# A change to a kernel

A Trainium2 kernel in raw Bass. Each change is traced through the code before it is run; then its result is given, and at the end why.

## The inputs

From the reference program:

~~~python
D_MODEL = 1024
BATCH = 1
SEQ = 2048
DEPTH = 1
CTX_LEN = 256
GRID_W = 64
CONV_WIDTH = 512
HGRN_WIDTH = 512
MIX_WIDTH = CONV_WIDTH + HGRN_WIDTH
HGRN_HEAD_DIM = 128
HGRN_HEADS = HGRN_WIDTH // HGRN_HEAD_DIM
CONV_K = 31
CONV_PAD = (CONV_K - 1) // 2
CHUNK = 64
N_EXPERTS = 16
EXPERT_FF = D_MODEL
CAPACITY_FACTOR = 2
N_MOD = 6
EPS = 1e-6
OFF_CONV_A = 0
OFF_CONV_B = OFF_CONV_A + CONV_WIDTH
OFF_Q = OFF_CONV_B + CONV_WIDTH
OFF_I = OFF_Q + HGRN_WIDTH
OFF_FF = OFF_I + HGRN_WIDTH
OFF_FB = OFF_FF + HGRN_WIDTH
OFF_G = OFF_FB + HGRN_WIDTH
IN_COLS = OFF_G + HGRN_WIDTH
kernel_name = 'hymba_conformer_hgrn2_ecmoe_dit'
_drawn_inputs = setup_inputs
def setup_inputs(seed: int = 0) -> dict:
    key = jax.random.key(seed)
    ks = jax.random.split(key, 21)
    f32 = jnp.float32
    def nrm(k, shape, scale):
        return jax.random.normal(k, shape, f32) * scale
    return {
        'x': nrm(ks[0], (BATCH, SEQ, D_MODEL), 1.0),
        'c': nrm(ks[1], (BATCH, D_MODEL), 1.0),
        'ctx': nrm(ks[2], (BATCH, CTX_LEN, D_MODEL), 1.0),
        'c_ctx': nrm(ks[3], (D_MODEL,), 1.0),
        'ada_w': nrm(ks[4], (DEPTH, D_MODEL, N_MOD * D_MODEL), D_MODEL ** -0.5),
        'ada_b': nrm(ks[5], (DEPTH, N_MOD * D_MODEL), 0.02),
        'norm1_g': 1.0 + nrm(ks[6], (DEPTH, D_MODEL), 0.02),
        'w_in': nrm(ks[7], (DEPTH, D_MODEL, IN_COLS), D_MODEL ** -0.5),
        'conv_taps': nrm(ks[8], (DEPTH, CONV_K, CONV_WIDTH), CONV_K ** -0.5),
        'conv_bias': nrm(ks[9], (DEPTH, CONV_WIDTH), 0.02),
        'conv_ln_g': 1.0 + nrm(ks[10], (DEPTH, CONV_WIDTH), 0.02),
        'conv_ln_b': nrm(ks[11], (DEPTH, CONV_WIDTH), 0.02),
        'hgrn_lb_logits': nrm(ks[12], (DEPTH + 1, 2, HGRN_WIDTH), 0.5),
        'hgrn_norm_g': 1.0 + nrm(ks[13], (DEPTH, HGRN_WIDTH), 0.02),
        'w_out': nrm(ks[14], (DEPTH, MIX_WIDTH, D_MODEL), MIX_WIDTH ** -0.5),
        'norm2_g': 1.0 + nrm(ks[15], (DEPTH, D_MODEL), 0.02),
        'router_w': nrm(ks[16], (DEPTH, D_MODEL, N_EXPERTS), D_MODEL ** -0.5),
        'w_gate': nrm(ks[17], (DEPTH, N_EXPERTS, D_MODEL, EXPERT_FF), D_MODEL ** -0.5),
        'w_up': nrm(ks[18], (DEPTH, N_EXPERTS, D_MODEL, EXPERT_FF), D_MODEL ** -0.5),
        'w_down': nrm(ks[19], (DEPTH, N_EXPERTS, EXPERT_FF, D_MODEL), EXPERT_FF ** -0.5),
        'final_g': 1.0 + nrm(ks[20], (D_MODEL,), 0.02),
    }
def setup_inputs(seed=0):
    import zlib
    import numpy as np
    out = dict(_drawn_inputs(seed))
    spreads = {}
    factors = {'ctx': 6.908,
     'c_ctx': 5.569,
     'norm1_g': 2.703,
     'conv_bias': 16.882,
     'conv_ln_g': 34.736,
     'conv_ln_b': 38.463,
     'hgrn_norm_g': 13.742,
     'final_g': 8.747,
     'norm2_g': 8.0}
    for name, (base, spread) in spreads.items():
        noise = np.random.default_rng([zlib.crc32(name.encode()), seed]).standard_normal(out[name].shape)
        drawn = base * np.exp(spread * noise) if base else spread * noise
        out[name] = __import__('jax').numpy.asarray(drawn.astype(out[name].dtype))
    for name, factor in factors.items():
        out[name] = (out[name] * factor).astype(out[name].dtype)
    return out
~~~

## The kernel

This version passes the check below. Parts that the changes do not touch are left out, as marked.

~~~python
from contextlib import ExitStack
import concourse.bass as bass
from concourse import mybir
F32 = mybir.dt.float32
BF16 = mybir.dt.bfloat16
I32 = mybir.dt.int32
U32 = mybir.dt.uint32
ACT = mybir.ActivationFunctionType
ALU = mybir.AluOpType
AX = mybir.AxisListType
P = 128
D = 1024
KD = D // P
T = 2048
TC = 256
NT = T // P
SEG = 512
# ... lines 18 to 26 left out
NE = 16
# ... lines 28 to 32 left out
class Mem:
    def __init__(self, nc, ctx):
        self.nc, self.ctx = nc, ctx
    def sb(self, name, shape, dt=F32):
        return self.ctx.enter_context(self.nc.sbuf_tensor(name, shape, dt))
    def ps(self, name, shape, dt=F32):
        return self.ctx.enter_context(self.nc.psum_tensor(name, shape, dt))
    def sem(self, name):
        return self.nc.alloc_semaphore(name)
    def sems(self, name, n):
        return [self.sem(f"{name}{i}") for i in range(n)]
def wait(engine, sem, value):
    if not (isinstance(value, int) and value <= 0):
        engine.wait_ge(sem, value)
def peeled(engine, n, one):
    one(0)
    with engine.Fori(1, n) as i:
        one(i)
# ... lines 51 to 55 left out
        last = nc.tensor.matmul(out, ll, rh, start=False, stop=(k == n - 1))
    return last
def modulate_stage(nc, K, I, scr):
    NCH = 12
    groups = [(0, 2)] + [(2 + 4 * s, 4) for s in range(NSEG)]
    with nc.cleanup_on_exit(), ExitStack() as ctx:
# ... lines 62 to 76 left out
        junk = m.sb("junk", [P, D])
        ss = m.sb("ss", [P, 5, 4])
# ... lines 79 to 92 left out
        with nc.Block() as block:
            @block.sync
            def _(sp):
# ... lines 96 to 120 left out
            def _(pool):
                with nc.allow_non_contiguous_dma(reason="1024 single norm weights into columns"):
                    pool.dma_start(n1c[:], I["norm1_g"][0].rearrange("(k p) -> p k", p=P)).then_inc(col_in, 16)
                pool.dma_start(n2r[:], I["norm2_g"][0].partition_broadcast(P)).then_inc(n2_in, 16)
                for n in range(4, NCH):
                    pool.wait_ge(mod_sb, n + 1)
                    pool.dma_start(scr["modrows"][n - 4:n - 3, :], rows[0:1, n % 2, :]).then_inc(row_out[n % 2], 16)
                for s in range(2):
                    pool.wait_ge(row_out[s], 16 * (NCH - 4) // 2)
            @block.scalar
            def _(act):
                act.wait_ge(c_in, 32)
                nc.scalar.activation(cth[:], cc[:], ACT.Tanh, scale=0.5).then_inc(c_th, 1)
                def square(g, j):
# ... lines 135 to 141 left out
                    if j == n - 1:
                        act.wait_ge(ss_ok, t0 + n)
                        act.wait_ge(K["const_ok"], K["n_const"])
                        nc.scalar.activation(ss[:, g, 0:n], ss[:, g, 0:n], ACT.Sqrt, bias=K["eps"][:, 0:1],
                                             scale=1.0 / D).then_inc(std_ok, 1)
                for j in range(groups[0][1]):
                    square(0, j)
                for g, (t0, n) in enumerate(groups):
# ... lines 150 to 152 left out
                    for k in range(KD):
                        q = g * KD + k
                        act.wait_ge(tp_ps, q + 1)
                        nc.scalar.activation(K["hhi"][:, k, t0 * P:(t0 + n) * P], pt[q % 4][:, 0:n * P], ACT.Identity,
                                             bias=modc[:, k, s:s + 1], scale=A1[:, k, s:s + 1]).then_inc(hi_ok, 1)
# ... lines 158 to 160 left out
            def _(dve):
# ... lines 162 to 226 left out
            def _(pe):
# ... lines 228 to 265 left out
def conv_stage(nc, K, I, scr):
# ... lines 267 to 275 left out
    with nc.cleanup_on_exit(), ExitStack() as ctx:
        m = Mem(nc, ctx)
        wst = m.sb("wst", [P, 4, KD, P])
        whi = m.sb("whi", [P, 8, KD, P], BF16)
        wlo = m.sb("wlo", [P, 8, KD, P], BF16)
# ... lines 281 to 288 left out
        rs = m.sb("rs", [P, 2, SEG])
# ... lines 290 to 299 left out
        w_in, w_hi, w_lo = m.sems("cw_in", 4), m.sem("cw_hi"), m.sem("cw_lo")
# ... lines 301 to 303 left out
        y_ok, yh_ok, t_ok, o_ok, mh_ok, ml_ok = (m.sem("y_ok"), m.sem("yh_ok"), m.sem("t_ok"), m.sem("o_ok"),
# ... lines 305 to 309 left out
        with nc.Block() as block:
            @block.sync
            def _(sp):
                for s, (col, _) in enumerate(SLAB):
                    if s >= 4:
                        sp.wait_ge(w_lo, s - 3)
                    sp.dma_start(wst[:, s % 4], wv[:, :, col:col + P]).then_inc(w_in[s % 4], 16)
                for n in range(NSEG):
                    for c in range(NCT):
                        q = n * NCT + c
                        sp.wait_ge(ml_ok, q + 1)
                        for part, buf in ((0, mh), (1, ml)):
                            dst = scr["mixed"][4 * n:4 * n + 4, :, part, c, :]
                            sp.dma_start(dst.rearrange("t p j -> p t j"),
                                         buf[:, q % 2, :].rearrange("p (t j) -> p t j", j=P)).then_inc(m_out[q % 2], 16)
                for s in range(2):
                    sp.wait_ge(m_out[s], 32 * (NSEG * NCT // 2))
            @block.gpsimd
            def _(pool):
                with nc.allow_non_contiguous_dma(reason="per-channel constants into columns"):
                    for c in range(NCT):
                        pool.dma_start(taps[:, c, :], I["conv_taps"][0, :, c * P:(c + 1) * P].rearrange("k p -> p k"))\
                            .then_inc(par_in, 16)
                    pool.dma_start(cb[:], I["conv_bias"][0].rearrange("(c p) -> p c", p=P)).then_inc(par_in, 16)
                    pool.dma_start(lg[:, 0, :], I["conv_ln_g"][0].rearrange("(c p) -> p c", p=P)).then_inc(par_in, 16)
                    pool.dma_start(lg[:, 1, :], I["conv_ln_b"][0].rearrange("(c p) -> p c", p=P)).then_inc(par_in, 16)
                for j in range(JOBS):
                    pool.wait_ge(job_ok, j + 1)
                    if j < JV:
                        dst = scr["v"][:, :, j, :].rearrange("h p d -> p h d")
                        src = jb[:, j % 2].rearrange("p (h d) -> p h d", h=HEADS)
                    else:
                        what, r = ("q", j - JV) if j < JV + HEADS * NSEG else ("g", j - JV - HEADS * NSEG)
                        dst = scr[what][r // NSEG, :, r % NSEG * SEG:(r % NSEG + 1) * SEG]
                        src = jb[:, j % 2]
                    pool.dma_start(dst, src).then_inc(job_out[j % 2], 16)
                for i in range(2):
                    pool.wait_ge(job_out[i], 16 * (JOBS // 2))
            @block.scalar
            def _(act):
# ... lines 350 to 383 left out
                for n in range(NSEG):
# ... lines 385 to 404 left out
                    for c in range(NCT):
# ... lines 406 to 410 left out
                        nc.scalar.activation(y[:, q % 2], sl, ACT.Identity, bias=lg[:, 1, c:c + 1],
                                             scale=lg[:, 0, c:c + 1]).then_inc(yh_ok, 1)
# ... lines 413 to 423 left out
            def _(dve):
# ... lines 425 to 505 left out
            def _(pe):
# ... lines 507 to 565 left out
def heads_stage(nc, K, I, scr):
# ... lines 567 to 595 left out
    with nc.cleanup_on_exit(), ExitStack() as ctx:
        m = Mem(nc, ctx)
        wst = m.sb("hwst", [P, 2, KD, P])
        whi = m.sb("hwhi", [P, 2, KD, P], BF16)
        wlo = m.sb("hwlo", [P, 2, KD, P], BF16)
# ... lines 601 to 634 left out
        w_in, w_hi, w_lo = m.sems("hw_in", 2), m.sem("hw_hi"), m.sem("hw_lo")
# ... lines 636 to 644 left out
        y_ok, tg_ok, sg_ok, hm_ok, hmh_ok, hml_ok = (m.sem("hy_ok"), m.sem("tg_ok"), m.sem("sg_ok"), m.sem("hm_ok"),
# ... lines 646 to 655 left out
        with nc.Block() as block:
            @block.sync
            def _(sp):
# ... lines 659 to 685 left out
                def one(h, prev, nxt):
                    if prev:
                        store(h - 1)
                    wait(sp, sg_ok, h * NSEG)
                    sp.dma_start(gT[:], scr["g"][bass.ds(h, 1)].rearrange("h p t -> p (h t)")).then_inc(g_in, 16)
                    if nxt:
                        load(h + 1)
# ... lines 693 to 697 left out
            def _(pool):
# ... lines 699 to 751 left out
                def one(h, prev, nxt):
                    for i in range(NU):
                        if nxt or i + 1 < NU:
                            decay_k(h, i + 1)
                        if prev and 2 <= i < 2 + NSEG:
                            normed(h - 1, i - 2)
                        if nxt or i + 2 < NU:
                            keep(h, i + 2)
                        if prev and 3 <= i < 3 + NSEG:
                            low(h - 1, i - 3)
# ... lines 762 to 768 left out
            def _(act):
# ... lines 770 to 831 left out
                def one(h, prev, nxt):
                    for i in range(NU):
                        if prev and 3 <= i < 3 + NSEG:
                            cast(h - 1, i - 3)
                        if prev and i in (1, 2):
                            squares(h - 1, 2 * i - 2)
                            squares(h - 1, 2 * i - 1)
                        if nxt or i + 1 < NU:
                            exps(h, i + 1)
                        if prev and i in (1, 2):
                            deviation(h - 1, 2 * i - 2)
                        if nxt or i + 1 < NU:
                            turn(h, i + 1)
                        if nxt or i + 2 < NU:
                            gate(h, i + 2)
                            logs(h, i + 2)
                        if prev and i in (1, 2):
                            deviation(h - 1, 2 * i - 1)
                        if prev and 1 <= i < 1 + NSEG:
                            half_tanh(h - 1, i - 1)
                        if nxt and i in (7, 8):
                            split(h + 1, i - 7)
# ... lines 854 to 864 left out
            def _(dve):
# ... lines 866 to 986 left out
                def one(h, prev, nxt):
# ... lines 988 to 1023 left out
            def _(pe):
# ... lines 1025 to 1102 left out
                def one(h, prev, nxt):
                    for i in range(NU):
                        updates(h, i)
                        if prev and i in (1, 2):
                            mean(h - 1, 2 * i - 2)
                        project_and_output(h, i, prev, nxt, 0, 2 * KD)
                        if prev and i in (1, 2):
                            mean(h - 1, 2 * i - 1)
                        if nxt or i + 1 < NU:
                            scores(h, i + 1)
                        project_and_output(h, i, prev, nxt, 2 * KD, 3 * KD)
# ... lines 1114 to 1118 left out
def outproj_stage(nc, K, I, scr):
    with nc.cleanup_on_exit(), ExitStack() as ctx:
        m = Mem(nc, ctx)
        wst = m.sb("owst", [P, 2, KD, SEG])
        whi = m.sb("owhi", [P, KD, D], BF16)
        wlo = m.sb("owlo", [P, KD, D], BF16)
# ... lines 1125 to 1130 left out
        junk = m.sb("ojunk", [P, D])
        st = m.sb("st", [P, 2, 4])
# ... lines 1133 to 1144 left out
        w_in, w_hi, w_lo, r_in = m.sems("ow_in", 4), m.sem("ow_hi"), m.sem("ow_lo"), m.sem("or_in")
# ... lines 1146 to 1149 left out
        hi_ok, lo_ok, tp_ps, tp_ok, lg_ps, mx_ok, ex_ok, ri_ok, pr_ok, pt_ps, pt_ok = (
            m.sems("ohi", 2), m.sems("olo", 2), m.sems("otp", 2), m.sems("otc", 2), m.sems("olg", 2), m.sems("omx", 2),
            m.sems("oex", 2), m.sems("ori", 2), m.sems("opr", 2), m.sems("oppt", 2), m.sems("optc", 2))
        x1_out, row_out = m.sems("x1_out", 2), m.sems("orow_out", 2)
# ... lines 1154 to 1168 left out
        with nc.Block() as block:
            @block.sync
            def _(sp):
# ... lines 1172 to 1175 left out
                for w in range(4):
                    c, ks = piece(w)
                    sp.dma_start(wst[:, c, ks], wv[:, ks, c * SEG:(c + 1) * SEG]).then_inc(w_in[w], 16)
# ... lines 1179 to 1181 left out
                sp.dma_start(rw[:], I["router_w"][0].rearrange("(k p) e -> p k e", p=P)).then_inc(r_in, 16)
                for j, r in enumerate((0, 2, 1)):
                    sp.dma_start(mrow[:, j], scr["modrows"][2 * r:2 * r + 2, :].rearrange("a n -> (a n)")
                                 .partition_broadcast(P)).then_inc(r_in, 16)
                def load_x(t, p, n):
                    wait(sp, x1_ok[p], n)
                    sp.dma_start(xt[:, p], tile_rows(I["x"][0], t)).then_inc(x_in[p], 16)
                def store_x1(t, p, n):
                    wait(sp, x1_ok[p], n + 1)
                    sp.dma_start(tile_rows(scr["y"], t), x1[:, p]).then_inc(x1_out[p], 16)
                def store_row(t, p, n):
                    wait(sp, pr_ok[p], n + 1)
                    wait(sp, lo_ok[p], n + 1)
                    sp.dma_start(tile_rows(scr["rows"], t), row32[:, p]).then_inc(row_out[p], 16)
# ... lines 1196 to 1213 left out
                wait(sp, pt_ok[0], NT // 2)
                wait(sp, pt_ok[1], NT // 2)
                sp.dma_start(scr["pT"], pT[:]).then_inc(pT_out, 16)
                for s in range(2):
                    wait(sp, x1_out[s], 16 * NT // 2)
                    wait(sp, row_out[s], 16 * NT // 2)
                wait(sp, pT_out, 16)
            @block.gpsimd
            def _(pool):
                wait(pool, r_in, 64)
                def front(t, p, n):
                    wait(pool, x_in[p], n * 16 + 16)
                    wait(pool, t1_ok[p], n + 1)
                    wait(pool, x1_out[p], n * 16)
                    wait(pool, hn_ok[p], n)
                    nc.gpsimd.tensor_tensor(x1[:, p], xt[:, p], t1[:, p], ALU.add).then_inc(x1_ok[p], 1)
                    wait(pool, hn_ok[p], n + 1)
                    nc.gpsimd.tensor_tensor(h2[:, p], h2[:, p], mrow[:, 2], ALU.add).then_inc(h2_ok[p], 1)
                steps(pool, lambda t, p, n, have: front(t, p, n) if have[0] else None)
            @block.scalar
            def _(act):
                for w in range(4):
                    c, ks = piece(w)
                    wait(act, w_in[w], 16)
                    nc.scalar.activation(whi[:, ks, c * SEG:(c + 1) * SEG], wst[:, c, ks], ACT.Copy).then_inc(w_hi, 1)
                def front(t, p, n):
                    wait(act, x1_ok[p], n + 1)
                    nc.scalar.activation(junk[:], x1[:, p], ACT.Square, accum_out=st[:, p, 0:1]).then_inc(ss_ok[p], 1)
# ... lines 1242 to 1246 left out
                    nc.scalar.activation(row[:, p, 0:D], h2[:, p], ACT.Copy).then_inc(hi_ok[p], 1)
# ... lines 1248 to 1264 left out
            def _(dve):
                for w in range(4):
                    c, ks = piece(w)
                    wait(dve, w_hi, w + 1)
                    nc.vector.tensor_tensor(wlo[:, ks, c * SEG:(c + 1) * SEG], wst[:, c, ks],
                                            whi[:, ks, c * SEG:(c + 1) * SEG], ALU.subtract).then_inc(w_lo, 1)
# ... lines 1271 to 1276 left out
                def front(t, p, n):
                    wait(dve, sd_ok[p], n + 1)
                    nc.vector.reciprocal(st[:, p, 2:3], st[:, p, 1:2]).then_inc(rs_ok[p], 1)
# ... lines 1280 to 1285 left out
                    nc.vector.tensor_tensor(row[:, p, D:2 * D], h2[:, p], row[:, p, 0:D], ALU.subtract).then_inc(lo_ok[p], 1)
                def route(t, p, n):
# ... lines 1288 to 1290 left out
                    nc.vector.reciprocal(nm[:, p, 2:3], nm[:, p, 1:2]).then_inc(ri_ok[p], 1)
# ... lines 1292 to 1294 left out
                def collect(t, p, n):
                    wait(dve, pt_ps[p], n + 1)
                    nc.vector.tensor_copy(pT[:, bass.ds(t * P, P)], ppt).then_inc(pt_ok[p], 1)
# ... lines 1298 to 1308 left out
            def _(pe):
                def project(p, n, c):
                    if isinstance(n, int) and n == 0:
                        wait(pe, w_lo, 2 * c + 2)
# ... lines 1313 to 1352 left out
class ExpertWeights:
# ... lines 1354 to 1359 left out
    def __init__(self, m, I):
        self.mats = [I["w_gate"], I["w_up"], I["w_gate"], I["w_up"], I["w_down"], I["w_down"]]
        self.st = m.sb("mwst", [P, self.NS, KD, self.FH])
        self.hi = m.sb("mwhi", [P, self.NB, KD, self.FH], BF16)
        self.lo = m.sb("mwlo", [P, self.NB, KD, self.FH], BF16)
        self.loaded, self.hi_ok, self.lo_ok = m.sems("mw_in", self.NS), m.sem("mw_hi"), m.sems("mw_lo", self.NS)
    def load(self, sp, e, b):
        src = self.mats[b][0, bass.ds(e, 1), :, :].rearrange("e (k p) n -> p (e k) n", p=P)
        c = self.HALF_OF[b] * self.FH
        sp.dma_start(self.st[:, b % self.NS], src[:, :, c:c + self.FH]).then_inc(self.loaded[b % self.NS], 16)
    def half(self, r):
        return r // 2, slice(r % 2 * KD // 2, (r % 2 + 1) * KD // 2)
def topk_stage(nc, K, I, scr, EW):
# ... lines 1373 to 1375 left out
    with nc.cleanup_on_exit(), ExitStack() as ctx:
# ... lines 1377 to 1386 left out
        before = m.sb("before", [P, P])
# ... lines 1388 to 1403 left out
        with nc.Block() as block:
            @block.scalar
            def _(act):
                for r in range(EW.HEAD_START):
                    b, ks = EW.half(r)
                    act.wait_ge(EW.loaded[b], 16)
                    nc.scalar.activation(EW.hi[:, b, ks], EW.st[:, b, ks], ACT.Copy).then_inc(EW.hi_ok, 1)
            @block.sync
            def _(sp):
                sp.dma_start(pr[:], scr["pT"].rearrange("e (c w) -> (e c) w", w=W)).then_inc(p_in, 16)
                for b in range(EW.NS):
                    EW.load(sp, 0, b)
            @block.gpsimd
            def _(pool):
# ... lines 1418 to 1425 left out
                nc.gpsimd.affine_select(out=sv, in_=sv, compare_op=ALU.is_ge, fill=0.0, base=0,
                                        pattern=[[-NCK, NE], [0, NCK]], channel_multiplier=1).then_inc(cst, 1)
                pool.wait_ge(cst, 5)
                nc.gpsimd.affine_select(out=sv, in_=sv, compare_op=ALU.is_ge, fill=0.0, base=NCK - 1,
                                        pattern=[[NCK, NE], [0, NCK]], channel_multiplier=-1).then_inc(cst, 1)
# ... lines 1431 to 1433 left out
                for r in range(EW.HEAD_START - 1):
                    b, ks = EW.half(r)
                    pool.wait_ge(EW.hi_ok, r + 1)
                    nc.gpsimd.tensor_tensor(EW.lo[:, b, ks], EW.st[:, b, ks], EW.hi[:, b, ks], ALU.subtract)\
                        .then_inc(EW.lo_ok[b], 1)
            @block.vector
            def _(dve):
# ... lines 1441 to 1443 left out
                for b in range(STEPS):
# ... lines 1445 to 1449 left out
                    for j in range(3):
# ... lines 1451 to 1453 left out
                        nc.vector.tensor_scalar(tmp[:, j], pr[:], cand[:, p, j:j + 1], None, ALU.is_ge, ALU.add,
                                                accum_out=cnt3[:, p, j:j + 1]).then_inc(cnt_ok, 1)
# ... lines 1456 to 1467 left out
                nc.vector.tensor_tensor_scan(cg[:], onesw[:], gt[:], 0.0, ALU.mult, ALU.add).then_inc(ve, 1)
                nc.vector.tensor_tensor_scan(ce[:], onesw[:], eq[:], 0.0, ALU.mult, ALU.add).then_inc(ve, 1)
# ... lines 1470 to 1472 left out
                nc.vector.tensor_scalar(cg[:], cg[:], base[:, 0:1], None, ALU.add).then_inc(ve, 1)
                nc.vector.tensor_scalar(ce[:], ce[:], base[:, 1:2], base[:, 2:3], ALU.add, ALU.add).then_inc(ve, 1)
# ... lines 1475 to 1479 left out
                nc.vector.tensor_tensor(gt[:], gt[:], eq[:], ALU.add).then_inc(ve, 1)
                dve.wait_ge(ve, 9)
                nc.vector.tensor_scalar(gt[:], gt[:], -(NOT_A_SLOT + 1.0), NOT_A_SLOT, ALU.mult, ALU.add).then_inc(ve, 1)
                nc.vector.tensor_tensor(cg[:], cg[:], ce[:], ALU.add).then_inc(ve, 1)
                dve.wait_ge(ve, 11)
                nc.vector.tensor_tensor(slot[:], cg[:], gt[:], ALU.add).then_inc(slo, 1)
                dve.wait_ge(trp, 1)
                for half in range(2):
                    nc.vector.tensor_copy(sT[:, :, :, half], ptr[:, half, :].rearrange("p (e c) -> p e c", c=NCK))\
# ... lines 1489 to 1492 left out
                nc.vector.scalar_tensor_tensor(K["place"][:], hi[:].rearrange("p e c h -> p e (c h)"), -float(P),
                                               sT[:].rearrange("p e c h -> p e (c h)"), ALU.mult, ALU.add).then_inc(ve, 1)
                hv = hi[:].rearrange("p e c h -> p e (c h)")
                tv = tcol[:].rearrange("p c h -> p (c h)").unsqueeze(1).broadcast_to([P, NE, NT])
# ... lines 1497 to 1499 left out
                nc.vector.tensor_scalar(R[:, :, :, 0], R[:, :, :, 2], -1.0, pcol[:, 0:1], ALU.mult, ALU.add).then_inc(ve, 1)
                nc.vector.scalar_tensor_tensor(R[:, :, :, 1], R[:, :, :, 3], -1.0, tv, ALU.mult, ALU.add).then_inc(ve, 1)
            @block.tensor
            def _(pe):
                pe.wait_ge(cst, 7)
                for b in range(STEPS):
                    p = b % 2
                    pe.wait_ge(cnt_ok, 3 * b + 3)
                    nc.tensor.matmul(pc[:, 4 * p:4 * p + 3], same[:], cnt3[:, p], start=True, stop=True).then_inc(tot, 1)
                pe.wait_ge(fin, 2)
                nc.tensor.matmul(pc2[:, 0:2], before[:], cnt[:], start=True, stop=True)
                nc.tensor.matmul(pc2[:, 2:3], same[:], cnt[:, 0:1], start=True, stop=True).then_inc(ofs, 1)
                pe.wait_ge(slo, 1)
# ... lines 1513 to 1519 stand in the diff
        m = Mem(nc, ctx)
        rows32 = m.sb("mrows", [P, 2, ROWW], I32)
        rows = rows32[:].bitcast(BF16)
# ... lines 1523 to 1529 left out
        ysb = m.sb("ysb", [P, 2, D])
        g2 = m.sb("g2", [P, D])
        oneh = m.sb("oneh", [P, NT, P], BF16)
        Re = m.sb("Re", [P, NT, 4], BF16)
        iot = m.sb("iot", [P, P])
        idf = m.sb("idf", [P, 4])
        idn = m.sb("idn", [P, 2], I32)
# ... lines 1537 to 1542 stand in the diff
        ptx = [m.ps(f"ptx{i}", [P, 4, CAP], BF16) for i in range(2)]
        g2_in, iot_ok, fl_ok = m.sem("g2_in"), m.sem("iot_ok"), m.sem("fl_ok")
        oh_ok, id_ps, idf_ok, id_ok, idc_ok, gt_ok = (m.sem("oh_ok"), m.sem("id_ps"), m.sem("idf_ok"), m.sem("id_ok"),
                                                      m.sem("idc_ok"), m.sem("gt_ok"))
        got, tx_ps, tx_ok = m.sem("got"), m.sem("tx_ps"), m.sem("tx_ok")
# ... lines 1548 to 1557 stand in the diff
                def one(e):
                    for b in range(NB):
                        if b < NS and isinstance(e, int) and e == 0:
                            continue
                        if b == NS and isinstance(e, int) and e == 0:
                            wait(sp, got, 32)
# ... lines 1564 to 1569 stand in the diff
                    .then_inc(g2_in, 16)
                nc.gpsimd.memset(pflag[:], 0.0).then_inc(fl_ok, 1)
                wait(pool, fl_ok, 1)
                nc.gpsimd.iota(iot[:], [[1, P]], base=0, channel_multiplier=0,
                               allow_small_or_imprecise_dtypes=True).then_inc(iot_ok, 1)
                def carrier():
                    nc.gpsimd.tensor_tensor(pflag[:], pflag[:], pflag[:], ALU.mult).then_inc(fl_ok, 1)
                def prep(e, first=False):
                    wait(pool, fl_ok, 1 if first else e * 3 - 1)
                    wait(pool, id_ok, e + 1)
                    wait(pool, tx_ps, e * 4)
                    wait(pool, gt_ok, e)
                    carrier()
                    for s in range(2):
                        pool.indirect_dma_start(out=rows32[:, s, :], out_offset=None, in_=scr["rows"],
                                                in_offset=bass.IndirectOffsetOnAxis(ap=idn[:, s:s + 1], axis=0))\
                            .then_inc(got, 16)
                def body(e, nxt):
                    if nxt:
                        prep(e + 1)
                    wait(pool, put, e * 32)
                    for s in range(2):
                        wait(pool, y_ok, e * 4 + 2 * s + 2)
                        wait(pool, fl_ok, e * 3 + s + (3 if nxt else 2))
# ... lines 1594 to 1601 stand in the diff
                    wait(act, tx_ps, e * 4 + 2 * j + 1)
                    wait(act, gu_ps, e * 8)
                    nc.scalar.activation(xhi[:, 4 * j:4 * j + 4, :], ptx[0][:], ACT.Copy).then_inc(tx_ok, 1)
                def split(e, r):
                    e, (b, ks) = e + r // HALVES, EW.half(r % HALVES)
                    wait(act, w_in[b % NS], e * 32 + 16 * (b // NS) + 16)
                    if b < 2:
                        if not (isinstance(e, int) and e == 0):
                            wait(act, gu_ps, e * 8 - 4)
                    elif b < 4:
                        wait(act, gu_ps, e * 8)
                    else:
                        wait(act, d_ps, e * 4)
                    nc.scalar.activation(whi[:, b, ks], wst[:, b % NS, ks], ACT.Copy).then_inc(w_hi, 1)
                def hidden(e, j, nxt):
                    wait(act, gu_ps, e * 8 + j + 1)
# ... lines 1618 to 1621 left out
                    nc.scalar.activation(thb[:, j % 2], pgu[j % 2][:, 0, :], ACT.Tanh, scale=0.5).then_inc(mth_ok, 1)
                    if nxt or HEAD_START + j < HALVES:
                        split(e, HEAD_START + j)
# ... lines 1625 to 1638 stand in the diff
                experts(act, prep0, body)
            @block.vector
            def _(dve):
                wait(dve, iot_ok, 1)
                def token_list(e):
                    wait(dve, id_ps, e)
                    nc.vector.tensor_tensor(oneh[:], iot[:].unsqueeze(1).broadcast_to([P, NT, P]),
                                            K["place"][:, bass.ds(e, 1), :].rearrange("p e t -> p (e t)").unsqueeze(2)
                                            .broadcast_to([P, NT, P]), ALU.is_equal).then_inc(oh_ok, 1)
                    nc.vector.tensor_copy(Re[:], K["R"][:, bass.ds(e, 1), :, :].rearrange("p e t j -> p (e t) j"))\
                        .then_inc(oh_ok, 1)
                def numbers(e):
# ... lines 1651 to 1654 left out
                    wait(dve, idc_ok, e)
                    f2 = idf[:].rearrange("p (s a) -> p s a", a=2)
                    nc.vector.scalar_tensor_tensor(idn[:], f2[:, :, 1], float(P), f2[:, :, 0], ALU.mult, ALU.add)\
                        .then_inc(id_ok, 1)
                def turn(e, j):
                    wait(dve, tx_ps, e * 4 + 2 * j + 2)
                    wait(dve, gu_ps, e * 8)
                    nc.vector.tensor_copy(xlo[:, 4 * j:4 * j + 4, :], ptx[1][:]).then_inc(tx_ok, 1)
                def split(e, r):
                    e, (b, ks) = e + r // HALVES, EW.half(r % HALVES)
                    wait(dve, w_hi, e * HALVES + r % HALVES + 1)
                    nc.vector.tensor_tensor(wlo[:, b, ks], wst[:, b % NS, ks], whi[:, b, ks], ALU.subtract)\
                        .then_inc(w_lo[b % NS], 1)
                def hidden(e, j, nxt):
# ... lines 1669 to 1674 left out
                    nc.vector.scalar_tensor_tensor(thb[:, p], thb[:, p], 1.0, pgu[p][:, 0, :], ALU.add, ALU.mult)\
# ... lines 1676 to 1683 left out
                def weigh(e, s, c):
                    q = 2 * s + c
                    if isinstance(e, int) and e == 0 and q == 0:
                        wait(dve, g2_in, 16)
                    wait(dve, d_ps, e * 4 + q + 1)
# ... lines 1689 to 1694 stand in the diff
                    nc.vector.tensor_scalar(gate[:], probs[:, :, bass.ds(e + D, 1)]
                                            .rearrange("p s a -> p (s a)"), 0.5, None, ALU.mult).then_inc(gt_ok, 1)
                    for j in range(8):
                        hidden(e, j, nxt)
# ... lines 1699 to 1715 stand in the diff
                    turn(0, 0)
                    turn(0, 1)
                experts(dve, prep0, body)
            @block.tensor
            def _(pe):
                def token_list(e):
                    wait(pe, oh_ok, e * 2 + 2)
                    wait(pe, idf_ok, e)
                    for t in range(NT):
                        last = nc.tensor.matmul(pid, oneh[:, t, :], Re[:, t, :], start=(t == 0), stop=(t == NT - 1))
                    last.then_inc(id_ps, 1)
                def turn(e, j):
                    wait(pe, got, e * 32 + 32)
                    wait(pe, tx_ok, e * 4 + 2 * j)
                    for part in range(2):
                        for k in range(4):
                            for s in range(2):
                                c = part * D + (4 * j + k) * P
# ... lines 1734 to 1736 left out
                def body(e, nxt):
                    wait(pe, tx_ok, e * 4 + 4)
                    for f in range(8):
                        h, jj = f // 4, f % 4
                        if jj == 0:
                            for b in (2 * h, 2 * h + 1):
                                wait(pe, w_lo[b % NS], 2 * (e * 2 + b // NS + 1))
# ... lines 1744 to 1752 left out
                        last.then_inc(gu_ps, 1)
# ... lines 1754 to 1758 left out
                    for b in (4, 5):
                        wait(pe, w_lo[b % NS], 2 * (e * 2 + b // NS + 1))
                    for q in range(4):
                        s, c = q // 2, q % 2
                        wait(pe, y_ok, e * 4 + max(0, q - 1))
                        for k in range(KD):
# ... lines 1765 to 1767 left out
                            nc.tensor.matmul(pd[q % 2][:], fh, whi[:, 4 + c, k, :], start=(k == 0), stop=False)
                            nc.tensor.matmul(pd[q % 2][:], fh, wlo[:, 4 + c, k, :], start=False, stop=False)
                            last = nc.tensor.matmul(pd[q % 2][:], fl, whi[:, 4 + c, k, :], start=False,
# ... lines 1771 to 1773 left out
                            turn(e + 1, 1)
                def prep0(e):
                    token_list(0)
# ... lines 1777 to 1831 stand in the diff
        "modrows": nc.dram_tensor("s_modrows", [8, SEG], F32, kind=kind).ap(),
        "q": nc.dram_tensor("s_q", [HEADS, P, T], F32, kind=kind).ap(),
        "g": nc.dram_tensor("s_g", [HEADS, P, T], F32, kind=kind).ap(),
        "v": nc.dram_tensor("s_v", [HEADS, P, TC // P + NT, P], F32, kind=kind).ap(),
        "mixed": nc.dram_tensor("s_mixed", [NT, P, 2, KD, P], BF16, kind=kind).ap(),
        "rows": nc.dram_tensor("s_rows", [T, ROWW], I32, kind=kind).ap(),
        "pT": nc.dram_tensor("s_pT", [NE, T], F32, kind=kind).ap(),
        "y": nc.dram_tensor("s_y", [T, D], F32, kind=kind).ap(),
    }
    with ExitStack() as whole:
        m = Mem(nc, whole)
        K = {"ident": m.sb("ident", [P, P]), "identb": m.sb("identb", [P, P], BF16), "ones": m.sb("ones", [P, P]),
             "mean_cw": m.sb("mean_cw", [P, P]), "mean_p": m.sb("mean_p", [P, P]), "eps": m.sb("eps", [P, 1]),
             "const_ok": m.sem("const_ok"), "n_const": 8}
        with nc.Block() as block:
            @block.gpsimd
            def _(pool):
                for t, val in (("ident", 0.0), ("identb", 0.0), ("ones", 1.0), ("mean_cw", 1.0 / CW),
                               ("mean_p", 1.0 / P), ("eps", EPS)):
                    nc.gpsimd.memset(K[t][:], val).then_inc(K["const_ok"], 1)
                wait(pool, K["const_ok"], 6)
                for t in ("ident", "identb"):
                    nc.gpsimd.affine_select(out=K[t][:], in_=K[t][:], compare_op=ALU.not_equal, fill=1.0, base=0,
                                            pattern=[[-1, P]], channel_multiplier=1).then_inc(K["const_ok"], 1)
        with ExitStack() as mixer:
            mm = Mem(nc, mixer)
            K["hhi"] = mm.sb("hhi", [P, KD, TC + T], BF16)
            K["hlo"] = mm.sb("hlo", [P, KD, TC + T], BF16)
            modulate_stage(nc, K, I, scr)
            conv_stage(nc, K, I, scr)
            heads_stage(nc, K, I, scr)
        outproj_stage(nc, K, I, scr)
        K["place"] = m.sb("place", [P, NE, NT])
        K["R"] = m.sb("R", [P, NE, NT, 4], BF16)
# ... lines 1866 to 1873 stand in the diff
DEBUG = False
def kernel(**inputs):
    import numpy as np
# ... lines 1877 to 1884 left out
    o = nc.dram_tensor("out_0", (1, T, D), F32, kind="ExternalOutput").ap()
# ... lines 1886 to 1888 left out
~~~

## The check

Each version is built for the chip and then run in the instruction-level simulator with its race detector on. The run must end, and the outputs must be finite and agree with the reference within bounds. A version can fail by a data race, a semaphore race, a deadlock, NaN or inf, wrong values, a read of memory that it has not written, or a refusal by the build. The simulator fills memory that was never written with NaN and refuses most reads of bytes that still belong to an earlier tile. The race detector takes semaphore waits and drains, with what follows from them, as order. Queue order serves between TensorE's matmuls and transposes, except in the row-tile case below; on another engine it does not order a compute instruction's write after an earlier compute instruction's read, whatever the distance. It also counts as data races, when nothing orders them, two engines on one PSUM bank and 32-partition quadrant, reads included; two matmuls from different row tiles of one tiling mode into one bank and quadrant; and two Pool instructions in which different Q7 cores both read or both write the same 16 partitions, the cores being counted from each operand's start partition. A wait on an engine's compute instruction covers its earlier compute instructions. Most reads of SBUF or PSUM bytes last written under another tensor's name are refused, padding included.

## Change 1, to the kernel above

~~~diff
--- before.py
+++ after.py
@@ -1513,7 +1513,7 @@
                 for half in range(2):
                     last = nc.tensor.transpose(ptr[:, half, :], slot[:, half * P:(half + 1) * P], K["ident"][:])
                 last.then_inc(trp, 1)
-def moe_stage(nc, K, I, scr, EW):
+def moe_stage(nc, K, I, scr, EW, out):
     NB, NS, HALVES, HEAD_START = EW.NB, EW.NS, EW.HALVES, EW.HEAD_START
     wst, whi, wlo, w_in, w_hi, w_lo = EW.st, EW.hi, EW.lo, EW.loaded, EW.hi_ok, EW.lo_ok
     with nc.cleanup_on_exit(), ExitStack() as ctx:
@@ -1537,6 +1537,10 @@
         idc = m.sb("idc", [P, 2], I32)
         gate = m.sb("gate", [P, 2])
         pflag = m.sb("mpflag", [1, 1])
+        ygat = m.sb("ygat", [P, 2, D])
+        fg = m.sb("fg", [P, D])
+        msq = m.sb("msq", [P, NT + 4])
+        rst = m.sb("rst", [P, NT + 2])
         pgu = [m.ps(f"pgu{i}", [P, 2, CAP]) for i in range(2)]
         pd = [m.ps(f"pd{i}", [P, SEG]) for i in range(2)]
         pid = m.ps("pid", [P, SEG])[:, 0:4]
@@ -1548,10 +1552,23 @@
         gu_ps, mth_ok, sg_ok, hid_ok, fhi_ok, flo_ok = (m.sem("gu_ps"), m.sem("mth_ok"), m.sem("msg_ok"), m.sem("hid_ok"),
                                                         m.sem("fhi_ok"), m.sem("flo_ok"))
         d_ps, y_ok, put = m.sem("d_ps"), m.sem("my_ok"), m.sem("put")
-        def experts(engine, prep, body):
+        fg_in, yt_in, yt_sq, yt_sd, yt_rs, yt_ok, yt_out = (m.sem("fg_in"), m.sems("yt_in", 4), m.sem("yt_sq"), m.sem("yt_sd"),
+                                                            m.sem("yt_rs"), m.sem("yt_ok"), m.sem("yt_out"))
+        yg_in, yg_ok, yg_sq, yg_ms, yg_sd, yg_rs, yn_ok, yg_out = (
+            m.sem("yg_in"), m.sem("yg_ok"), m.sem("yg_sq"), m.sem("yg_ms"), m.sem("yg_sd"), m.sem("yg_rs"), m.sem("yn_ok"),
+            m.sem("yg_out"))
+        LAST = NE - 1
+        GROUPS = [0, 1, 3, 2]
+        ORDER = [4 * g + i for g in GROUPS for i in range(4)]
+        late = whi[:, 0:2].rearrange("p b k n -> p (b k n)").bitcast(F32)
+        junk = wlo[:, 0:2].rearrange("p b k n -> p (b k n)").bitcast(F32)
+        def row_tile(t):
+            g, r = t // 4, slice(t % 4 * D, (t % 4 + 1) * D)
+            return late[:, r] if g == 3 else wst[:, g].rearrange("p k n -> p (k n)")[:, r]
+        def experts(engine, prep, body, last=None):
             prep(0)
             peeled(engine, NE - 1, lambda e: body(e, True))
-            body(NE - 1, False)
+            (last or body)(LAST, False)
         with nc.Block() as block:
             @block.sync
             def _(sp):
@@ -1564,6 +1581,18 @@
                         wait(sp, w_lo[b % NS], 2 * (e * 2 + b // NS))
                         EW.load(sp, e, b)
                 peeled(sp, NE, one)
+                def row_group(g):
+                    for t in range(4 * g, 4 * g + 4):
+                        sp.dma_start(row_tile(t), scr["y"][t * P:(t + 1) * P, :]).then_inc(yt_in[g], 16)
+                sp.dma_start(fg[:], I["final_g"].partition_broadcast(P)).then_inc(fg_in, 16)
+                wait(sp, put, LAST * 32)
+                for g in range(2):
+                    wait(sp, w_lo[g], 2 * (LAST * 2 + 2))
+                    row_group(g)
+                wait(sp, gu_ps, LAST * 8 + 4)
+                row_group(3)
+                wait(sp, w_lo[2], 2 * (LAST * 2 + 2))
+                row_group(2)
             @block.gpsimd
             def _(pool):
                 pool.dma_start(g2[:], scr["modrows"][6:8, :].rearrange("a n -> (a n)").partition_broadcast(P))\
@@ -1594,8 +1623,23 @@
                         carrier()
                         pool.indirect_dma_start(out=scr["y"], out_offset=bass.IndirectOffsetOnAxis(ap=idc[:, s:s + 1], axis=0),
                                                 in_=ysb[:, s, :], in_offset=None, compute_op=ALU.add).then_inc(put, 16)
-                experts(pool, lambda e: prep(e, True), body)
-                wait(pool, put, NE * 32)
+                def last(e, nxt):
+                    wait(pool, put, e * 32)
+                    for s in range(2):
+                        pool.indirect_dma_start(out=ygat[:, s, :], out_offset=None, in_=scr["y"],
+                                                in_offset=bass.IndirectOffsetOnAxis(ap=idn[:, s:s + 1], axis=0))\
+                            .then_inc(yg_in, 16)
+                    for n, t in enumerate(ORDER):
+                        wait(pool, yt_ok, n + 1)
+                        pool.dma_start(out[0, t * P:(t + 1) * P, :], row_tile(t)).then_inc(yt_out, 16)
+                    wait(pool, yt_out, 16 * NT)
+                    for s in range(2):
+                        wait(pool, yn_ok, 2 * s + 2)
+                        pool.indirect_dma_start(out=out_rows, out_offset=bass.IndirectOffsetOnAxis(ap=idn[:, s:s + 1], axis=0),
+                                                in_=ygat[:, s, :], in_offset=None).then_inc(yg_out, 16)
+                out_rows = out.rearrange("a t d -> (a t) d")
+                experts(pool, lambda e: prep(e, True), body, last)
+                wait(pool, yg_out, 32)
             @block.scalar
             def _(act):
                 def turn(e, j):
@@ -1625,14 +1669,47 @@
                     wait(act, hid_ok, e * 8 + j + 1)
                     wait(act, d_ps, e * 4)
                     nc.scalar.activation(fhi[:, j, :], hb[:, j % 2], ACT.Copy).then_inc(fhi_ok, 1)
+                def row_squares(n):
+                    t = ORDER[n]
+                    wait(act, yt_in[t // 4], 64)
+                    if n == 0:
+                        wait(act, gu_ps, LAST * 8 + 4)
+                    else:
+                        wait(act, yt_sq, n)
+                    nc.scalar.activation(junk[:, 0:D], row_tile(t), ACT.Square, scale=D ** -0.5,
+                                         accum_out=msq[:, t:t + 1]).then_inc(yt_sq, 1)
+                    if n % 4 == 3:
+                        wait(act, yt_sq, n + 1)
+                        nc.scalar.activation(rst[:, t - 3:t + 1], msq[:, t - 3:t + 1], ACT.Sqrt, bias=K["eps"][:, 0:1])\
+                            .then_inc(yt_sd, 1)
+                def gathered_squares(q):
+                    s, c = q // 2, q % 2
+                    wait(act, yg_ok, q + 1)
+                    if q >= 1:
+                        wait(act, yg_sq, q)
+                    nc.scalar.activation(junk[:, D:D + SEG], ygat[:, s, c * SEG:(c + 1) * SEG], ACT.Square, scale=D ** -0.5,
+                                         accum_out=msq[:, NT + q:NT + q + 1]).then_inc(yg_sq, 1)
+                def gathered_deviation(s):
+                    wait(act, yg_ms, s + 1)
+                    nc.scalar.activation(rst[:, NT + s:NT + s + 1], msq[:, NT + 2 * s:NT + 2 * s + 1], ACT.Sqrt,
+                                         bias=K["eps"][:, 0:1]).then_inc(yg_sd, 1)
                 def body(e, nxt):
                     for j in range(8):
                         hidden(e, j, nxt)
-                    if nxt:
-                        for q in range(4):
+                        if not nxt and j >= 4:
+                            row_squares(2 * j - 8)
+                            row_squares(2 * j - 7)
+                    for q in range(4):
+                        if nxt:
                             if q < 2:
                                 turn(e + 1, q)
                             split(e, HEAD_START + 8 + q)
+                        else:
+                            for n in range(8 + 4 * q, min(NT, 12 + 4 * q)):
+                                row_squares(n)
+                            gathered_squares(q)
+                            if q % 2 == 1:
+                                gathered_deviation(q // 2)
                 def prep0(e):
                     turn(0, 0)
                     turn(0, 1)
@@ -1689,6 +1766,33 @@
                     wait(dve, put, e * 32)
                     nc.vector.scalar_tensor_tensor(ysb[:, s, c * SEG:(c + 1) * SEG], pd[q % 2][:], gate[:, s:s + 1],
                                                    g2[:, c * SEG:(c + 1) * SEG], ALU.mult, ALU.mult).then_inc(y_ok, 1)
+                def row_scaled(n):
+                    t = ORDER[n]
+                    if n == 0:
+                        wait(dve, fg_in, 16)
+                    if n % 4 == 0:
+                        wait(dve, yt_sd, n // 4 + 1)
+                        nc.vector.reciprocal(rst[:, t:t + 4], rst[:, t:t + 4]).then_inc(yt_rs, 1)
+                        wait(dve, yt_rs, n // 4 + 1)
+                    nc.vector.scalar_tensor_tensor(row_tile(t), row_tile(t), rst[:, t:t + 1], fg[:], ALU.mult, ALU.mult)\
+                        .then_inc(yt_ok, 1)
+                def gathered(q):
+                    s, c = q // 2, q % 2
+                    half = ygat[:, s, c * SEG:(c + 1) * SEG]
+                    wait(dve, yg_in, 32)
+                    wait(dve, y_ok, LAST * 4 + q + 1)
+                    nc.vector.tensor_tensor(half, half, ysb[:, s, c * SEG:(c + 1) * SEG], ALU.add).then_inc(yg_ok, 1)
+                def gathered_scaled(s):
+                    wait(dve, yg_sq, 2 * s + 2)
+                    i = NT + 2 * s
+                    nc.vector.tensor_tensor(msq[:, i:i + 1], msq[:, i:i + 1], msq[:, i + 1:i + 2], ALU.add).then_inc(yg_ms, 1)
+                    wait(dve, yg_sd, s + 1)
+                    nc.vector.reciprocal(rst[:, NT + s:NT + s + 1], rst[:, NT + s:NT + s + 1]).then_inc(yg_rs, 1)
+                    wait(dve, yg_rs, s + 1)
+                    for c in range(2):
+                        half = ygat[:, s, c * SEG:(c + 1) * SEG]
+                        nc.vector.scalar_tensor_tensor(half, half, rst[:, NT + s:NT + s + 1], fg[:, c * SEG:(c + 1) * SEG],
+                                                       ALU.mult, ALU.mult).then_inc(yn_ok, 1)
                 def body(e, nxt):
                     wait(dve, got, e * 32 + 32)
                     wait(dve, y_ok, e * 4)
@@ -1699,17 +1803,27 @@
                         if j == 0 and nxt:
                             token_list(e + 1)
                         if j == 2:
-                            wait(dve, put, e * 32)
-                            nc.vector.tensor_copy(idc[:], idn[:]).then_inc(idc_ok, 1)
                             if nxt:
+                                wait(dve, put, e * 32)
+                                nc.vector.tensor_copy(idc[:], idn[:]).then_inc(idc_ok, 1)
                                 numbers(e + 1)
+                        if not nxt and j >= 6:
+                            row_scaled(2 * j - 12)
+                            row_scaled(2 * j - 11)
                     wait(dve, gt_ok, e + 1)
                     for q in range(4):
                         if nxt:
                             if q < 2:
                                 turn(e + 1, q)
                             split(e, HEAD_START - 1 + 8 + q)
+                        else:
+                            for n in range(4 + 4 * q, min(NT, 8 + 4 * q)):
+                                row_scaled(n)
                         weigh(e, q // 2, q % 2)
+                        if not nxt:
+                            gathered(q)
+                            if q % 2 == 1:
+                                gathered_scaled(q // 2)
                 def prep0(e):
                     token_list(0)
                     numbers(0)
@@ -1777,55 +1891,6 @@
                     turn(0, 0)
                     turn(0, 1)
                 experts(pe, prep0, body)
-def finish_stage(nc, K, I, scr, out):
-    with nc.cleanup_on_exit(), ExitStack() as ctx:
-        m = Mem(nc, ctx)
-        NBUF = 4
-        yt = m.sb("yt", [P, NBUF, D])
-        junk = m.sb("fjunk", [P, D])
-        fg = m.sb("fg", [P, D])
-        st = m.sb("fst", [P, NBUF, 4])
-        fg_in, y_in, y_out = m.sem("fg_in"), m.sems("fy_in", NBUF), m.sems("fy_out", NBUF)
-        ss, sd, rs, ok = m.sem("fss"), m.sem("fsd"), m.sem("frs"), m.sem("fok")
-        with nc.Block() as block:
-            @block.sync
-            def _(sp):
-                sp.dma_start(fg[:], I["final_g"].partition_broadcast(P)).then_inc(fg_in, 16)
-                def one(i):
-                    for b in range(NBUF):
-                        wait(sp, y_out[b], i * 16)
-                        sp.dma_start(yt[:, b], scr["y"][bass.ds((i * NBUF + b) * P, P), :]).then_inc(y_in[b], 16)
-                peeled(sp, NT // NBUF, one)
-            @block.gpsimd
-            def _(pool):
-                def one(i):
-                    for b in range(NBUF):
-                        wait(pool, ok, i * NBUF + b + 1)
-                        pool.dma_start(out[0, bass.ds((i * NBUF + b) * P, P), :], yt[:, b]).then_inc(y_out[b], 16)
-                peeled(pool, NT // NBUF, one)
-                for b in range(NBUF):
-                    wait(pool, y_out[b], 16 * NT // NBUF)
-            @block.scalar
-            def _(act):
-                def one(i):
-                    for b in range(NBUF):
-                        wait(act, y_in[b], i * 16 + 16)
-                        nc.scalar.activation(junk[:], yt[:, b], ACT.Square, accum_out=st[:, b, 0:1]).then_inc(ss, 1)
-                        wait(act, ss, i * NBUF + b + 1)
-                        nc.scalar.activation(st[:, b, 1:2], st[:, b, 0:1], ACT.Sqrt, bias=K["eps"][:, 0:1], scale=1.0 / D)\
-                            .then_inc(sd, 1)
-                peeled(act, NT // NBUF, one)
-            @block.vector
-            def _(dve):
-                wait(dve, fg_in, 16)
-                def one(i):
-                    for b in range(NBUF):
-                        wait(dve, sd, i * NBUF + b + 1)
-                        nc.vector.reciprocal(st[:, b, 2:3], st[:, b, 1:2]).then_inc(rs, 1)
-                        wait(dve, rs, i * NBUF + b + 1)
-                        nc.vector.scalar_tensor_tensor(yt[:, b], yt[:, b], st[:, b, 2:3], fg[:], ALU.mult, ALU.mult)\
-                            .then_inc(ok, 1)
-                peeled(dve, NT // NBUF, one)
 def build(nc, I, out, debug=False):
     kind = "ExternalOutput" if debug else "Internal"
     scr = {
@@ -1866,8 +1931,7 @@
         with nc.cleanup_on_exit(), ExitStack() as experts:
             EW = ExpertWeights(Mem(nc, experts), I)
             topk_stage(nc, K, I, scr, EW)
-            moe_stage(nc, K, I, scr, EW)
-        finish_stage(nc, K, I, scr, out)
+            moe_stage(nc, K, I, scr, EW, out)
 _INS = ["x", "c", "ctx", "c_ctx", "ada_w", "ada_b", "norm1_g", "w_in", "conv_taps", "conv_bias", "conv_ln_g",
         "conv_ln_b", "hgrn_lb_logits", "hgrn_norm_g", "w_out", "norm2_g", "router_w", "w_gate", "w_up", "w_down",
         "final_g"]
~~~

### Trace

1. The hunks in the diff's order.
   - `moe_stage` gains `out`.
   - New SBUF: `ygat` [P,2,D], `fg` [P,D], `msq` [P,NT+4], `rst` [P,NT+2].
   - New semaphores `fg_in`, `yt_*`, `yg_*` and `yn_ok`; views `late` (of `whi[:, 0:2]`) and `junk` (of `wlo[:, 0:2]`); `row_tile`, `ORDER` and a `last` argument of `experts`.
   - SP loads rows of `scr["y"]` into `wst` and `late`.
   - Pool's last expert gathers `y`, stores row tiles, then scatters to `out`.
   - ACT gains squares and deviations. DVE gains scalings and sums, and the `idc` copy happens only under `nxt`.
   - `finish_stage` and its call go.

2. Shapes. The waits `2 * (e * 2 + b // NS + 1)` with six matrices give NB=6 and NS=3. The indices HEAD_START+8+q with q up to 3 give HALVES=12. A slot `wst[:, g]` holds 8*512 = 4096 floats, four rows of 1024. `late` is 2*8*512 = 8192 bf16, 4096 floats, also four rows. `row_tile` serves g=0,1,2 from `wst` and g=3 from `late`, and all slices fit.

3. Space, in bytes per partition.
   - Constants with `place` and `R`: about 5,400.
   - Expert weights: 3*16384 + 2*6*8192 = 147,456.
   - Old moe tensors: `mrows` near 8,320, `ysb` 8,192, `g2` 4,096, `oneh` 4,096, `iot` and `Re` 640, small ones about 160. Lines 1523 to 1529 are left out. Their uses suggest xhi, xlo, fhi and flo at 4,096 each and thb and hb at 2,048 each, 20,480.
   - New: 8,192 + 4,096 + 80 + 72, about 12,450.
   - The sum is about 211,300 against about 208 KiB. It fits by about 1.5 KiB, with the hidden lines inferred.

4. Can SP overwrite live weights in `wst`? Each slot takes two blocks of two halves per expert, so `w_lo[g]` ends at 4*16 = 64. SP waits `2 * (LAST * 2 + 2)` = 64. DVE's split waits `w_hi`, so ACT's reads of the slot are finished too. The slot is dead for groups 0, 1 and 2.

5. Is `late` still read by PE? `wait(sp, gu_ps, LAST * 8 + 4)` = 124 comes after f=0..3 of the last expert, which use blocks 0 and 1. Blocks 2 and 3 serve f=4..7, and the down product uses 4 and 5. No split writes blocks 0 or 1 in the last trip: ACT is at r = HEAD_START+j, and DVE at one less. ACT's `row_squares(0)` waits the same value before writing `junk`. `gathered_squares` follows on ACT, and its bytes D to D+SEG are covered by that wait. ACT rewrites of `junk` wait `yt_sq` n or `yg_sq` q, so they are ordered.

6. DRAM `y`. SP waits `put` 480 before its first row load, and Pool waits 480 before the gathers. That is all scatters of experts 0 to 14. The last expert no longer scatters, so nothing writes `y` afterwards.

7. Does `idn` survive until the final scatter? `numbers(15)` runs in body(14) at j=2, and `prep(15)` on Pool waits `id_ok` 16. No later `numbers` runs. Dropping `idc` in the last trip removes increments of `idc_ok` and `fl_ok`. Their waiters sit in `numbers(e+1)`, `prep` and the old body's scatter, none of which runs in the last trip. The missing `carrier` leaves the explicit waits directly before the DMAs.

8. ACT and DVE by hand for the last expert. ACT squares n=0,1 at j=4, 2,3 at j=5, then 4..7 by j=7. `ORDER` is 0..7, 12..15, 8..11. After n=3, `wait(act, yt_sq, 4)` and the Sqrt over columns 0..3 give `yt_sd` 1. DVE scales n=0,1 at j=6, waiting `yt_sd` 1, which ACT reaches at j=5 needing only `hid_ok` for j=5. Group 1 needs `w_lo[1]`, whose last half r=9 is split near j=4. No circle.

9. The q loop. ACT q=0: n=8..11, then `yg_ok` 1. DVE q=0: n=4..7 (`yt_sd` 2 from j=7), weigh, gathered(0). DVE q=1: n=8..11 needs `yt_sd` 3, given by ACT before its wait on `yg_ok` 1. Then gathered(1), and `gathered_scaled(0)` waits `yg_sq` 2. ACT q=1 does n=12..15 with `yt_in[2]`, which hangs only on `w_lo[2]`, then square 1, then waits `yg_ms` 1, which DVE gives before waiting `yg_sd` 1. DVE q=2 takes n=12..15 with `yt_sd` 4 already given. At q=3 the ranges are empty and the pair for s=1 closes alike. PE's `y_ok` waits are met by the weighs, in the same order as before.

10. Read-after-write on one engine. `row_scaled` waits `yt_rs` after the reciprocal. `yt_sd` carries ACT's wait on `yt_in` 64 and its completed squares, so the in-place scaling follows both the load and the read. `gathered` waits `yg_in` 32 and `y_ok` 60+q+1, covering the DVE write of `ysb`. `gathered_scaled` waits `yg_sq` 2s+2, which implies `yg_ok`, before it rewrites `ygat`. The `msq` sum reaches ACT through `yg_ms`, and `rst[NT+s]` comes back through `yg_sd` and `yg_rs`. Highest columns are NT+3 and NT+1, inside the tensors.

11. Shared DMA semaphores. `yt_in[g]` is read only at 64, `yt_out` only at 256, and `yg_in` and `yg_out` only at 32. Each is a full total, so partial completions cannot satisfy a wait early. The Trainium skill's DMA page warns of exactly that case, and it does not arise.

12. Output writes. Could a base row land after its corrected row? Pool waits `yt_out` 16*NT before any scatter to `out`. Each scatter waits `yn_ok` 2 or 4, both halves of that s. The last expert's tokens are distinct, so the two scatters do not overlap. Stores from `row_tile` wait `yt_ok` n+1 in the same `ORDER`. `out_rows` is assigned before `last` is called.

13. Values. Square with scale D^-0.5 = 1/32 sums to the mean square, and Sqrt adds eps. Two half sums are added for gathered rows. `ysb[:, s]` and `ygat[:, s]` share the slot order of `idn[:, s]`. Gathered rows take y plus the last contribution, then norm and `fg`, which matches the old finish. `fg` is loaded by SP, and DVE waits `fg_in` 16.

14. Operands: bitcast float views in SBUF, fp32 activations with an fp32 accumulator, and indirect DMAs from Pool. No new PSUM use.

15. Weighing. The riskiest accesses are the row loads into `whi[:, 0:2]` and `wst`, closed by `gu_ps` 124 and `w_lo` 64, and the scatter over `out`, closed by `yt_out` 256. The remaining doubt is the narrow space sum with hidden lines. The forecast is a pass.

Verdict before the run: it passes the check (chance of passing: 85 in 100).

### Result

The version passed the check. It also gave the right result on a Trainium2 chip.

## Why change 1 passed

A near version deadlocked:

~~~text
DeadlockException: Deadlock detected!
simulate(): machine quiescent with 10 timeline(s) still parked — deadlock:
  Core 0: DVE waits for ACT, ACT waits for DVE.
  The program has branches, so an instruction said to be still to come may never run.
  Core 0: DVE is stuck at I-12565 (Reciprocal, kernel.py:1775): yt_sd (Sem135) is 3 and must be >= 4. ACT I-12088 (Activation, kernel.py:1683) would add 1, but comes 6 instructions after I-12079, where ACT is stuck.
[cut]
~~~

From that version to this one:

~~~diff
--- before.py
+++ after.py
@@ -1706,6 +1706,6 @@
                             split(e, HEAD_START + 8 + q)
                         else:
-                            row_squares(8 + 2 * q)
-                            row_squares(9 + 2 * q)
+                            for n in range(8 + 4 * q, min(NT, 12 + 4 * q)):
+                                row_squares(n)
                             gathered_squares(q)
                             if q % 2 == 1:
~~~

It holds because the last expert's ACT and DVE loops hand work to each other in an order with no circle. The riskiest place is the q loop.

DVE scales `range(4 + 4 * q, min(NT, 8 + 4 * q))` before `gathered(q)`, so at q=2 it needs `yt_sd` 4 before it can give `yg_ok` 3. ACT gives `yt_sd` 4 only after square n=15. The line `for n in range(8 + 4 * q, min(NT, 12 + 4 * q)):` puts n=12..15 in ACT's q=1, before its waits on `yg_ok` 2 and 3. The squares thus stay one group ahead of the scaling.

The near version had `row_squares(8 + 2 * q)` and `row_squares(9 + 2 * q)`. There ACT had done 8 to 13 by q=2, then waited `yg_ok` 3 in `gathered_squares(2)`. DVE stood in `row_scaled(12)`, at the reciprocal behind `yt_sd` 4. That matches the message: `yt_sd` "is 3 and must be >= 4", and ACT's adding Activation comes 6 instructions after its stuck one. That ACT's stuck wait is the one on `yg_ok` 3 follows from the code; the message does not name it.

The deciding rule, that each engine meets its waits in its program order, comes from the code and the message.

The trace in hindsight. Step 9 decided it: it places squares 12..15 in ACT's q=1 and finds `yt_sd` 4 "already given" when DVE reaches q=2.

- Step 7: "Dropping `idc` in the last trip removes increments of `idc_ok` and `fl_ok`". The `fl_ok` increments come from `carrier()`, which the last trip no longer calls.
- Step 8: "needing only `hid_ok` for j=5". ACT also waits `d_ps` 60, `yt_in[0]` 64 and `gu_ps` 124.
- Step 9: "hangs only on `w_lo[2]`". SP first passes `put` 480, `w_lo[0]` and `w_lo[1]` 64, and `gu_ps` 124.

Step 3's sum rests on left-out lines, and step 8's "near j=4" on an unprinted HEAD_START. The pass settles the space doubt; the chip run gave the right result.

To carry over. When two engines exchange work in both directions inside unrolled loops, write out for each trip which semaphore value each engine needs before the one it gives; a producer that advances by fewer items per trip than its consumer can fall behind and close a circle in a later trip.
